# A change to a kernel

A Trainium2 kernel in Tile. Each change is traced through the code before it is run; then its result is given, and at the end why.

## The inputs

From the reference program:

~~~python
D_MODEL = 1024
BATCH = 1
SEQ = 1024
DEPTH = 2
GRID_W = 64
CTX_LEN = 256
N_MIXERS = 4
Q_BLOCK = 128
ROPE_BASE = 10000.0
EPS = 1e-6
NEG_INF = -1e30
GQA_HEADS = 16
GQA_KV_HEADS = 4
GQA_HEAD_DIM = 64
MLA_HEADS = 16
MLA_NOPE_DIM = 64
MLA_ROPE_DIM = 32
MLA_V_DIM = 64
MLA_Q_LORA = 384
MLA_KV_LORA = 256
DIFF_HEADS = 8
DIFF_HEAD_DIM = 64
NA_HEADS = 16
NA_HEAD_DIM = 64
NA_ROWS = 8
NA_COLS = 16
NA_QROWS = Q_BLOCK // GRID_W
FFN_DIM = 2816
kernel_name = 'hybrid_prefix_dit_trunk'
_drawn_inputs = setup_inputs
def setup_inputs(seed: int = 0) -> dict:
    key = jax.random.key(seed)
    ks = iter(jax.random.split(key, 32))
    D = D_MODEL
    def nrm(shape, scale=1.0):
        return jax.random.normal(next(ks), shape, jnp.float32) * scale
    def gain(shape):
        return 1.0 + nrm(shape, 0.02)
    la, lb, lc, ld = (len(range(m, DEPTH, N_MIXERS)) for m in range(N_MIXERS))
    gqa_in = (GQA_HEADS + 2 * GQA_KV_HEADS) * GQA_HEAD_DIM
    mla_in = MLA_Q_LORA + MLA_KV_LORA + MLA_ROPE_DIM
    return {
        'x': nrm((BATCH, SEQ, D)),
        'c': nrm((BATCH, D)),
        'ctx': nrm((BATCH, CTX_LEN, D)),
        'c_ctx': nrm((D,)),
        'ada_w': nrm((DEPTH, D, 6 * D), 0.5 * D ** -0.5),
        'ada_b': nrm((DEPTH, 6 * D), 0.02),
        'norm1_g': gain((DEPTH, D)),
        'norm2_g': gain((DEPTH, D)),
        'ffn_w_up': nrm((DEPTH, D, 2 * FFN_DIM), D ** -0.5),
        'ffn_conv_w': nrm((DEPTH, 3, 2 * FFN_DIM), 3 ** -0.5),
        'ffn_conv_b': nrm((DEPTH, 2 * FFN_DIM), 0.02),
        'ffn_w_down': nrm((DEPTH, FFN_DIM, D), FFN_DIM ** -0.5),
        'gqa_w_in': nrm((la, D, gqa_in), D ** -0.5),
        'gqa_q_norm_g': gain((la, GQA_HEAD_DIM)),
        'gqa_k_norm_g': gain((la, GQA_HEAD_DIM)),
        'gqa_w_out': nrm((la, GQA_HEADS * GQA_HEAD_DIM, D), (GQA_HEADS * GQA_HEAD_DIM) ** -0.5),
        'mla_w_in': nrm((lb, D, mla_in), D ** -0.5),
        'mla_q_norm_g': gain((lb, MLA_Q_LORA)),
        'mla_kv_norm_g': gain((lb, MLA_KV_LORA)),
        'mla_w_uq': nrm((lb, MLA_Q_LORA, MLA_HEADS * (MLA_NOPE_DIM + MLA_ROPE_DIM)), MLA_Q_LORA ** -0.5),
        'mla_w_ukv': nrm((lb, MLA_KV_LORA, MLA_HEADS * (MLA_NOPE_DIM + MLA_V_DIM)), MLA_KV_LORA ** -0.5),
        'mla_w_out': nrm((lb, MLA_HEADS * MLA_V_DIM, D), (MLA_HEADS * MLA_V_DIM) ** -0.5),
        'diff_w_in': nrm((lc, D, 3 * D), D ** -0.5),
        'diff_lambda': nrm((lc, 4, DIFF_HEAD_DIM), 0.1),
        'diff_subln_g': gain((lc, 2 * DIFF_HEAD_DIM)),
        'diff_w_out': nrm((lc, D, D), D ** -0.5),
        'na_w_in': nrm((ld, D, 3 * D), D ** -0.5),
        'na_rpb': nrm((ld, NA_HEADS, 2 * NA_ROWS - 1, 2 * NA_COLS - 1), 0.05),
        'na_w_out': nrm((ld, D, D), D ** -0.5),
        'final_norm_g': gain((D,)),
    }
def setup_inputs(seed=0):
    import zlib
    import numpy as np
    out = dict(_drawn_inputs(seed))
    spreads = {}
    factors = {'ctx': 5.872,
     'norm1_g': 8.0,
     'norm2_g': 6.404,
     'ffn_conv_b': 6.96,
     'gqa_q_norm_g': 8.0,
     'gqa_k_norm_g': 8.0,
     'mla_q_norm_g': 8.0,
     'mla_kv_norm_g': 8.0,
     'final_norm_g': 2.922}
    for name, (base, spread) in spreads.items():
        noise = np.random.default_rng([zlib.crc32(name.encode()), seed]).standard_normal(out[name].shape)
        drawn = base * np.exp(spread * noise) if base else spread * noise
        out[name] = jnp.asarray(drawn.astype(out[name].dtype))
    for name, factor in factors.items():
        out[name] = (out[name] * factor).astype(out[name].dtype)
    return out
~~~

## The kernel

This version passes the check below. Parts that the changes do not touch are left out, as marked.

~~~python
import heapq
import numpy as np
from contextlib import ExitStack
import concourse.bass as bass
import concourse.tile as tile
from concourse import mybir
from concourse.masks import make_identity
F32 = mybir.dt.float32
F32R = mybir.dt.float32r
BF16 = mybir.dt.bfloat16
AF = mybir.ActivationFunctionType
ALU = mybir.AluOpType
# ... lines 13 to 15 left out
P = 128
D = 1024
NX = 1024
NC = 256
NT = NX + NC
DC = D // P
GRID_W = 64
EPS = 1e-6
MROW_WAIT = 2.5
TAIL_WAIT = 4.0
PO_WAIT = 0.3
# ... lines 27 to 32 stand in the diff
DOWN1 = 13.5
ADA0 = (0, 3)
ADAP = 6.0
ADA1P = 12.0
PACE1 = 0.9
PIN = ("act", "dve", "pool")
PINB = ()
CTXW = 4.0
SILW = 3.5
PAIRS = (4,)
FFN = 2816
FC = FFN // P
ROPE_BASE = 10000.0
XB = [(0, 512, 0), (512, 1024, 0)]
CB = [(1024, 1280, 1)]
SPLIT = ((0, NX), (NX, NT))
# ... lines 49 to 56 left out
class Wide:
    def __init__(self, x, c):
        self.x, self.c = x, c
    def __getitem__(self, idx):
# ... lines 61 to 63 left out
        a, b = cols.start or 0, NT if cols.stop is None else cols.stop
# ... lines 65 to 68 left out
class Emitter:
# ... lines 70 to 74 left out
    def spawn(self, gen, delay=0.0):
        self.n += 1
        heapq.heappush(self.q, (self.now + delay, self.n, gen))
        self._run()
# ... lines 79 to 102 left out
def build(ctx, tc, A, out):
    nc = tc.nc
    class Engine:
        def __init__(self, name, eng):
            self.name, self.eng = name, eng
        def __getattr__(self, op):
            fn = getattr(self.eng, op)
# ... lines 110 to 115 left out
    em = Emitter()
    cp = ctx.enter_context(tc.tile_pool(name="const", bufs=1))
    wp = ctx.enter_context(tc.tile_pool(name="weights", bufs=3))
    bp = ctx.enter_context(tc.tile_pool(name="blocks", bufs=30))
    sp = ctx.enter_context(tc.tile_pool(name="small", bufs=3))
    ps = ctx.enter_context(tc.tile_pool(name="psum", bufs=2, space=PSUM))
    dr = ctx.enter_context(tc.tile_pool(name="dram", bufs=1, space=DRAM))
# ... lines 123 to 140 left out
    def pp(dt=F32):
        return bp.tile([P, 1024], dt, tag="pp", name=nm("pp"), bufs=4)
    def s2(dt=F32):
        return bp.tile([P, 512], dt, tag="s2", name=nm("s2"), bufs=4)
    def pD():
        return ps.tile([P, 1024], F32, tag="D", name=nm("psD"), bufs=2)
# ... lines 147 to 150 left out
    def load(dst, src):
        return tc.keep_in_program_order(nc.sync.dma_start(dst, src))
    def store(dst, src):
        nc.sync.dma_start(dst, src)
    def f(ap):
        return ap.bitcast(F32)
    def mm(o, l, r, start=True, stop=True, tp=None, more=False):
        n = r.shape[-1]
        if r.dtype == F32:
            c = max(4 * n, 4 * l.shape[-1]) / 2400.0 * (1.0 if tp is None else 0.5 if l.shape[-1] == 64 else 0.28)
        elif r.dtype == F32R:
# ... lines 162 to 195 left out
    order = [("w_in", 8, 1024), ("w_in", 9, 1024)]
# ... lines 197 to 239 left out
    def mm3(o, wh, wl, xh, xl, first=True, last=True, more=False):
        mm(o, wh, xh, first, False, more=more)
        mm(o, wh, xl, False, False, more=more)
        mm(o, wl, xh, False, last, more=more)
    def gemm(o, w, K, xh, xl, t0, t1, woff=0, wst=P, M=P, ks=None):
        wh, wl = w
# ... lines 246 to 249 left out
    def ada_group(i, g, pace):
# ... lines 251 to 258 left out
        acc = None
        for k in range(DC):
            raws, nxt = nxt, (fetch(k + 1) if pace == 0 and k + 1 < DC else None)
            yield pace
            acc = acc or pB()
# ... lines 264 to 280 left out
    def ada_slow(i, pace):
        for g in range(3):
            tot = blk()
            for k in range(0, DC, 2):
# ... lines 285 to 291 left out
                acc = pB()
# ... lines 293 to 314 left out
    class Norm:
# ... lines 316 to 325 left out
        def add(self, src, t0, t1, c=None):
            n = t1 - t0
            if t0 not in self.acc:
                self.acc[t0] = s2()
                act.activation(self.acc[t0][:, :n], src[:, t0:t1], AF.Square)
            else:
                sq = s2()
                act.activation(sq[:, :n], src[:, t0:t1], AF.Square)
                eng = pool if self.spread and self.cnt[t0] % 2 else dve
                eng.tensor_tensor(self.acc[t0][:, :n], self.acc[t0][:, :n], sq[:, :n], ALU.add)
            self.cnt[t0] += 1
        def finish(self, t0, t1, kind, wait=1.5):
            assert self.cnt[t0] == self.C
            n = t1 - t0
            nt = n // P
            acc = self.acc.pop(t0)
            yield wait
            ss = pB()
            for i in range(nt):
                mm(ss[:, i:i + 1], acc[:, i * P:(i + 1) * P], ones[:, 0:1])
            r = rstd(ss[:, :nt], nt, self.inv)
            bc = s4()
            dve.tensor_copy(bc[:, :n].rearrange("p (a b) -> p a b", b=P),
                            r[:, :nt].unsqueeze(2).to_broadcast([P, nt, P]))
            yield 1.8
            rb = pB()
            for i in range(nt):
                tr(rb[:, i * P:(i + 1) * P], bc[:, i * P:(i + 1) * P])
            yield 0.2
            before = self.order[:self.order.index(t0)]
            while not self.gate() or any(self.done[b] < self.C for b in before):
                yield 0.3
            for c in self.seq(t0):
                self.produce(c, t0, t1, kind, rb[:, :n])
                self.done[t0] += 1
                yield self.pace * n / 512
        def ready(self, t0, c=None):
            return self.done[t0] > (self.C - 1 if c is None else c)
    def modulated(src, i, which, blocks, w=NT):
# ... lines 365 to 367 left out
        def produce(c, t0, t1, kind, rb):
# ... lines 369 to 382 left out
            eng = dve if c % 2 else pool
            eng.tensor_tensor(hl[c][:, t0:t1], t[:, :n], f(hh[c][:, t0:t1]), ALU.subtract)
        return Norm(DC, 1.0 / D, blocks, produce), hh, hl
    def halves(norm_src, i, which, blocks):
        src = norm_src
        full = len(blocks) == 3
        st = {}
        H = dict(hh=[None] * DC, hl=[None] * DC, T=[None] * 4)
        gh, gl = [], []
        tt, tu = [None] * 4, [None] * 4
        def cut(hi, lo, t, eng):
            act.copy(hi, t)
            eng.tensor_tensor(lo, t, f(hi), ALU.subtract)
# ... lines 396 to 434 left out
        norm = Norm(DC, 1.0 / D, blocks, produce)
        norm.order = [0, NX, 512] if full else [0, 512]
        norm.seq = lambda t0: (0, 4, 1, 5, 2, 6, 3, 7) if t0 == 512 else range(DC)
        return norm, H
    def proj_ps(full=True):
# ... lines 440 to 442 left out
        if full:
            bl.append((b[:, 0:256], NX, NT))
        return d, b, bl
    def first_tiles(norm, keys, hh, hl, blocks, full, done):
        wts = [weight(*k) for k in keys]
        pss = [proj_ps(full) for _ in keys]
        for bi, (t0, t1, _) in enumerate(blocks):
            for k in range(DC):
                em.until(lambda: norm.ready(t0, k))
# ... lines 452 to 455 left out
    def unit_max(u, pace):
        nq, full = u["nq"], u["full"]
# ... lines 458 to 461 left out
        for h in range(2):
            kap = u["ak"][h]
            for qp in range(0, nqt, 2):
                bc = pB()
                for dq in range(2):
                    qap = u["aq"][h][:, (qp + dq) * P:(qp + dq + 1) * P]
                    mm(bc[:, dq * 256:(dq + 1) * 256], qap, kap[:, NX:NT])
                dst = mx[:, h * nqt + qp:h * nqt + qp + 2, 2] if full else m[:, h * nqt + qp:h * nqt + qp + 2]
                dve.reduce_max(dst, bc.rearrange("p (a b) -> p a b", a=2), axis=AX.X)
                yield pace
                if full:
                    for dq in range(2):
                        qap = u["aq"][h][:, (qp + dq) * P:(qp + dq + 1) * P]
                        for j in range(2):
                            b = pB()
                            mm(b, qap, kap[:, j * 512:(j + 1) * 512])
                            dve.reduce_max(mx[:, h * nqt + qp + dq, j:j + 1], b, axis=AX.X)
                            yield pace
        if full:
            dve.reduce_max(m, mx, axis=AX.X)
# ... lines 482 to 484 left out
        dve.scalar_tensor_tensor(mb[:, :w, 1], m[:, :w], -1.0, mb[:, :w, 0], ALU.mult, ALU.subtract)
# ... lines 486 to 490 left out
        for h in range(2):
            act.copy(u["mrow"][h], pr[32 * h:32 * h + 2, :nq])
# ... lines 493 to 499 left out
    def weigh(u, po, pt, kc, first, last):
        nq = u["nq"]
        for h in range(2):
            mm(po[64 * h:64 * h + 64, :nq], u["v"](h, kc), pt[:, h * nq:(h + 1) * nq], first, last, tp=(0, 64 * h))
    def tail(u, po, acc, wait):
# ... lines 505 to 507 left out
        act.copy(o[:, :nq], po[:, :nq])
        yield wait
        pss = pB()
        for h in range(2):
            mm(pss[64 * h:64 * h + 64, :nq], ones, acc[:, h * nq:(h + 1) * nq], tp=(0, 64 * h))
# ... lines 513 to 519 left out
    def ctx_unit(make, scale):
# ... lines 521 to 527 left out
        for kc in (8, 9):
            S = pB()
            scores(u, S, kc)
            pt = pp()
            act.activation(pt[:, :2 * nq], S[:, :2 * nq], AF.Exp, scale=scale)
            pts.append(pt)
# ... lines 534 to 539 left out
    class Attention:
        def __init__(self, makes, scale, pace):
            self.makes, self.scale, self.pace = makes, scale, pace
            self.n = len(makes)
            self.units = [dict() for _ in makes]
        def prep(self, i):
            while i and "prepped" not in self.units[i - 1]:
                yield 0.5
            yield from self.makes[i](self.units[i])
            self.units[i]["prepped"] = True
        def maxima(self):
            for u in self.units:
# ... lines 552 to 554 left out
        def start(self, prep):
            self.units[0]["wait"] = MROW0
            em.spawn(self.prep(0) if prep else self.maxima())
        def run(self, extra=None):
            em.spawn(self.prep(1))
            pend = None
            def flush():
                u, po, pt, i, last = pend
                weigh(u, po, pt, i, i == 0, last)
                if i == 0:
                    u["p0"] = pt
                elif i == 1:
                    u["acc"] = s4()
                    pool.tensor_tensor(u["acc"], u.pop("p0"), pt, ALU.add)
                elif i in PAIRS:
                    u["pair"] = pt
# ... lines 571 to 577 stand in the diff
                em.until(lambda: "ready" in u)
                if i + 2 < self.n:
                    em.spawn(self.prep(i + 2), 1.0)
                if extra:
                    extra(i)
                po = None
                for k in range(10):
                    S = pD()
                    scores(u, S, k)
                    pt = pp()
                    act.activation(pt, S, AF.Exp, scale=self.scale)
                    if pend is not None:
                        flush()
                    po = po if po is not None else pB()
                    pend = (u, po, pt, k, k == 9)
            flush()
    def out_proj(i, wname, oh, ol, xsrc, blocks, norm, w, avail, xs, spill=None, ahead=None):
        full = w == NT
        gx = []
        def evac(oc, bi, d, b):
            t0, t1, kind = blocks[bi]
            o = d[:, t0:t1] if t0 < NX else b[:, 0:256]
            x = xs[oc]
            dve.scalar_tensor_tensor(x[:, t0:t1], o, ADA[i][:, 16 + oc, kind:kind + 1], x[:, t0:t1],
                                     ALU.mult, ALU.add)
            norm.add(x, t0, t1)
            if spill is not None:
                em.spawn(keep(oc, t0, t1))
        def keep(oc, t0, t1):
            yield 2.0
            if spill[oc] is None:
                spill[oc] = dr.tile([P, w], F32, name=f"xr{i}_{oc}")
            store(spill[oc][:, t0:t1], xs[oc][:, t0:t1])
        for pair in range(4):
            ocs = (2 * pair, 2 * pair + 1)
            wts, pss = [], []
            if pair == 3 and ahead:
                em.spawn(ahead(), 1.0)
            for oc in ocs:
                xs[oc] = wide(gx, F32, full)
                load(xs[oc][:, :NX], xsrc[oc][:, :NX])
                if full:
                    load(xs[oc][:, NX:], xsrc[oc][:, NX:])
# ... lines 621 to 623 left out
            if pair == 0:
                for k0, k1 in ((0, DC - 1), (DC - 1, DC)):
                    for j in range(2):
                        for bi, (t0, t1, _) in enumerate(blocks):
# ... lines 628 to 630 left out
                            if k1 == DC:
                                evac(ocs[j], bi, *pss[j][:2])
            elif pair < 3:
                for j in range(2):
                    for bi, (t0, t1, _) in enumerate(blocks):
                        gemm(pss[j][2][bi][0], wts[j], DC, oh, ol, t0, t1)
                        evac(ocs[j], bi, *pss[j][:2])
            else:
                for t0 in norm.order:
                    bi = [b[0] for b in blocks].index(t0)
                    t0, t1, kind = blocks[bi]
                    for j in range(2):
                        gemm(pss[j][2][bi][0], wts[j], DC, oh, ol, t0, t1)
                        evac(ocs[j], bi, *pss[j][:2])
                    em.spawn(norm.finish(t0, t1, kind))
    def ffn(i, xs, norm, hh, hl, blocks, w, after, side=None):
        full = w == NT
# ... lines 648 to 654 left out
        def gate(c, part, u, gh, gl):
# ... lines 656 to 659 left out
            act.copy(gh, u[0])
            yield 1.0
            pool.tensor_tensor(gl, u[0], f(gh), ALU.subtract)
# ... lines 663 to 674 left out
        def down_evac(oc, o, t0, t1, kind):
            x = xs[oc][:, t0:t1]
            dve.scalar_tensor_tensor(x, o, ADA[i][:, 40 + oc, kind:kind + 1], x, ALU.mult, ALU.add)
        def down_block(c, wt, oc, t0, t1, kind):
            o = pB()[:, :t1 - t0]
            gh, gl = gs[c][t0 // NX]
            b0, b1 = t0 % NX, t0 % NX + t1 - t0
            a = slice(oc * P, (oc + 1) * P)
            mm3(o, wt[0][:, a], wt[1][:, a], gh[:, b0:b1], gl[:, b0:b1])
# ... lines 684 to 688 left out
        for c in range(FC):
# ... lines 690 to 696 left out
            if c == 0:
# ... lines 698 to 700 left out
                for t0, t1, kind in blocks:
                    outs = [ds[t][:, t0:t1] if t0 < NX else cps[:, t * 256:(t + 1) * 256] for t in range(2)]
                    for k, t in ([(k, t) for k in range(DC) for t in range(2)] if t0 < NX else
                                 [(k, t) for t in range(2) for k in range(DC)]):
                        em.until(lambda: norm.ready(t0, k))
# ... lines 706 to 741 left out
        after.spread = True
        wd = weight(f"w_dn{i}", c)
        em.until(lambda: len(gs[c]) == (2 if full else 1))
        for t0, t1, kind in blocks:
# ... lines 746 to 751 left out
    def lohalf(t):
        return f(t[:, 512:1024])
    def cut(t, src, eng):
        act.copy(t[:, 0:512], src)
        eng.tensor_tensor(t[:, 512:1024], src, f(t[:, 0:512]), ALU.subtract)
    class Up:
        PR = dict(P1=("A11", "B11"), P2=("A12", "B21"), P3=("S4", "B22"), P4=("A22", "T4"), P5=("S1", "T1"),
                  P6=("S2", "T2"), P7=("S3", "T3"), Q1=("A21", "B11"), Q2=("A22", "B21"),
                  V1=("A11", 0), V2=("A12", 4), G1=("A21", 0), G2=("A22", 4))
        def __init__(self, i, norm, H, full):
# ... lines 762 to 765 left out
            self.gscr = [dr.tile([P, 3584], F32, name=f"g{i}_{p}") for p in range(FC // 2)]
            self.cscr = [dr.tile([P, NC], F32, name=f"gc{i}_{c}") for c in range(FC)] if full else None
        def load(self, c, j):
            if c >= FC:
                return
            o, w, t = self.ops[c], self.w, "rb" if j else "ra"
            o[t] = pp() if j else wtile("wraw", F32)
            load(o[t][:, 0:512], w[c][:, j * 512:j * 512 + 512])
            load(o[t][:, 512:1024], w[FC + c][:, j * 512:j * 512 + 512])
# ... lines 775 to 778 left out
        def sums(self, c):
            a11, a12, a21, a22 = (self.quad(c, n) for n in ("A11", "A12", "A21", "A22"))
            dve.tensor_tensor(a22, a21, a22, ALU.add)
            dve.tensor_tensor(a21, a11, a21, ALU.subtract)
            dve.tensor_tensor(a11, a22, a11, ALU.subtract)
            dve.tensor_tensor(a12, a12, a11, ALU.subtract)
        def split(self, c, n, eng=None):
# ... lines 786 to 793 left out
        def mov(self, name, k):
            H = self.H
# ... lines 796 to 806 left out
        def step(self, c, n, k):
            s = self.st[c]
            wn, xn = self.PR[n]
            w = self.ops[c][wn]
            wh, wl = w[:, k * P:(k + 1) * P], w[:, 512 + k * P:512 + (k + 1) * P]
# ... lines 812 to 827 left out
            more = n in ("P6", "P7", "P4", "P3")
# ... lines 829 to 874 left out
        def conv(self, c, which):
# ... lines 876 to 890 left out
            scr = self.gscr[c // 2]
            g0, g1 = self.st[c - 1].pop("oval"), s.pop("oval")
            dve.tensor_tensor(x[:, 512:1024], g1[:, 512:1024], g0[:, 512:1024], ALU.subtract)
            dve.tensor_tensor(g0[:, 512:1024], g0[:, 512:1024], g0[:, 0:512], ALU.subtract)
            dve.tensor_tensor(x[:, 0:512], g1[:, 512:1024], g0[:, 512:1024], ALU.subtract)
# ... lines 896 to 901 left out
            dve.tensor_tensor(g1[:, 0:512], g1[:, 0:512], x[:, 0:512], ALU.subtract)
            yield 1.0
            store(scr[:, 3072:3584], g1[:, 0:512])
        def ahead(self):
            self.load(0, 0)
            self.load(0, 1)
# ... lines 908 to 914 left out
        def run(self, tail):
            em.until(lambda: "go" in self.ops[0])
            ctx = self.full
            seq = [[(0, "P1")], [(0, "P2")], [(0, "Q1")], [(0, "Q2")]]
            seq += ctx * [[(0, "V1")], [(0, "V2")], [(0, "G1")], [(0, "G2")]]
            seq += [[(1, "P1")]] + ctx * [[(1, "V1")]] + [[(0, "P6"), (0, "P5")], [(0, "P7")], [(0, "P3")]]
            for c in range(1, FC + 1):
                if c > 1 and c < FC:
                    seq += [[(c, "P1")]] + ctx * [[(c, "V1")]]
                if c > 1:
                    seq += [[(c - 1, "P3")]] + ctx * [[(c - 1, "G1")]] + [[(c - 1, "P4")]] + ctx * [[(c - 1, "G2")]]
                if c < FC:
                    seq += [[(c, "P6")], [(c, "P5")], [(c, "P2")]] + ctx * [[(c, "V2")]] + [[(c, "P7")]]
            late = None
            for g in seq:
                if g[0] == (2, "P1"):
                    pinned.update(PIN)
                self.before(*g[0])
                if g[0] == (FC - 1, "P7" if ctx else "P1"):
                    em.spawn(tail())
                for k in range(4):
                    for c, n in g:
                        self.step(c, n, k)
                if late:
                    self.after(*late)
                    late = None
                for c, n in g:
                    if n == "P1" and ctx and c:
                        late = c, n
                    else:
                        self.after(c, n)
        def before(self, c, n):
            sp = self.split
            if c == 0:
                if n == "P1":
                    sp(0, "A21")
                    self.sums(0)
                elif n == "P2":
                    sp(0, "S2")
                    sp(0, "S1")
                elif n == ("V2" if self.full else "Q1"):
                    sp(0, "S3")
                    sp(0, "S4")
                    self.load(1, 0)
                    self.load(1, 1)
                elif n == ("G2" if self.full else "Q2"):
                    sp(1, "A11")
                elif n == "P6":
# ... lines 963 to 966 left out
                    self.sums(1)
                elif n == "P7":
                    sp(1, "S2")
                elif n == "P3":
                    sp(1, "S1")
                return
            if n == "P1" and c > 1:
# ... lines 974 to 977 left out
            elif n == "P3" and c + 1 < FC:
                self.sums(c + 1)
                sp(c + 1, "S2")
            elif n == "P4" and c + 1 < FC:
                sp(c + 1, "S1")
            elif n == "P6":
                sp(c, "S3")
                self.load(c + 1, 0)
            elif n == "P2":
                sp(c, "S4")
                self.load(c + 1, 1)
            elif n == "P7":
                sp(c + 1, "A11")
    class Down:
        ORDER = (("P1", "A11", 0), ("P2", "A12", 1024), ("P4", "A22", 3072), ("P5", "S1", 512), ("P6", "S2", 2048),
                 ("P7", "S3", 2560), ("P3", "S4", 1536))
        NP = FC // 2
        def __init__(self, i, up, xr, xs, after):
            self.i, self.up, self.xr, self.xs, self.norm = i, up, xr, xs, after
            self.w = A[f"w_dn{i}"]
# ... lines 998 to 1004 stand in the diff
        def raw(self, p, j, half):
            if self.R[p][j] is None:
                self.R[p][j] = wtile("wraw", F32) if self.full and p + j == 0 else blk()
            load(self.R[p][j][:, half * 512:half * 512 + 512], self.w[2 * p + j][:, half * 512:half * 512 + 512])
# ... lines 1009 to 1015 stand in the diff
                    load(f(t[:, 256:512]), self.up.cscr[p])
                    if p >= 4 and p < 12:
                        k = p % 4
                        if k == 0:
                            self.xc = s4()
                        self.xs[p - 4] = Wide(self.xs[p - 4], self.xc[:, k * 256:k * 256 + 256])
# ... lines 1022 to 1032 stand in the diff
                    load(self.xs[oc], self.xr[oc][:, 0:NX])
                self.fetched += 1
# ... lines 1035 to 1041 stand in the diff
                        cut(t, r[:, j * 512:j * 512 + 512], (pool, dve)[j])
                    g = self.gop[q, p]
                    act.copy(g[:, 0:256], f(g[:, 256:512]))
# ... lines 1045 to 1051 stand in the diff
                    a11, a21, a12, a22 = (r[:, a:a + 512] for r in (r0, r1) for a in (0, 512))
                    dve.tensor_tensor(a22, a21, a22, ALU.add)
# ... lines 1054 to 1063 stand in the diff
            yield 8.0
            self.cuts(1)
        def run(self, hook=None):
            pinned.clear()
            pinned.update(PINB)
            X = Y = None
            for s, (q, p) in enumerate(self.steps):
                if hook and (q, p) == (6, 5):
# ... lines 1072 to 1104 stand in the diff
                for h in range(2):
                    mm3(Z[j][:, h * 256:h * 256 + 256], w[h][:, j * P:(j + 1) * P],
                        w[h][:, 512 + j * P:512 + (j + 1) * P], g[:, 0:256], g[:, 256:512], c == 0 and h == 0,
                        c == FC - 1, True)
                if c == FC - 1:
                    for h in range(2):
                        oc = j + 4 * h
                        x = self.xs[oc][:, NX:NT]
# ... lines 1113 to 1125 stand in the diff
    xs = [wide(gx) for _ in range(DC)]
    hh, hl = [None] * DC, [None] * DC
    modA = cp.tile([P, DC, 2], F32, name="modA01")
    def fetch_x(t0, t1):
        for c in range(DC):
            load(xs[c][:, t0:t1], A["xT"][c * P:(c + 1) * P, t0:t1])
    def squares(t0, t1):
        n = t1 - t0
        acc = s2()
        for c in range(DC):
            sq = s2() if c else acc
            act.activation(sq[:, :n], xs[c][:, t0:t1], AF.Square)
            if c:
                dve.tensor_tensor(acc[:, :n], acc[:, :n], sq[:, :n], ALU.add)
        return acc
    def spread(acc, t0, t1):
# ... lines 1142 to 1144 left out
        for i in range(nt):
            mm(ss[:, i:i + 1], acc[:, i * P:(i + 1) * P], ones[:, 0:1])
        r = rstd(ss[:, :nt], nt, 1.0 / D)
# ... lines 1148 to 1153 left out
    def scaled(rb, t0, t1, *cs):
        for c in cs:
            dve.tensor_tensor(xs[c][:, t0:t1], rb, xs[c][:, t0:t1], ALU.mult)
    def shifted(c, t0, t1, kind):
# ... lines 1158 to 1160 left out
        act.activation(hh[c][:, t0:t1], xs[c][:, t0:t1], AF.Identity, scale=sa, bias=sb)
        pool.tensor_scalar(t[:, :n], xs[c][:, t0:t1], sa, sb, ALU.mult, ALU.add)
        dve.tensor_tensor(hl[c][:, t0:t1], t[:, :n], f(hh[c][:, t0:t1]), ALU.subtract)
    halfs = {}
    def fetch_a(h, *ks):
        for k in ks:
            r = s4()
            load(r.rearrange("p (a b) -> p a b", a=2),
# ... lines 1169 to 1179 left out
    def ada_half(h):
        sb = s2()
        act.copy(sb, halfs.pop(h))
# ... lines 1183 to 1209 left out
    wts = [ws["parts"].pop(j) for j in range(2)]
# ... lines 1211 to 1216 left out
        t0, t1, _ = ALLB[bi]
# ... lines 1218 to 1222 left out
    acc = squares(512, NX)
# ... lines 1224 to 1227 left out
    rb = spread(acc, 512, NX)
# ... lines 1229 to 1233 left out
    fetch_x(NX, NT)
# ... lines 1235 to 1242 left out
    acc = squares(NX, NT)
# ... lines 1244 to 1248 left out
    load(cos0, A["cs0"][0])
    load(sin0, A["cs0"][1])
    for c in range(4, DC):
        shifted(c, 512, NX, 0)
    rb = spread(acc, NX, NT)
    scaled(rb, NX, NT, *range(DC))
    first(1, 4, 5, 6, 7)
    for c in range(DC):
        shifted(c, NX, NT, 1)
# ... lines 1258 to 1283 left out
        for t0, t1 in ((0, 512), (512, 1024), (1024, 1280)):
# ... lines 1285 to 1315 left out
        for t0, t1 in SPLIT:
# ... lines 1317 to 1319 left out
        for t0, t1 in SPLIT:
# ... lines 1321 to 1323 left out
    def unit0(c, t0, t1):
        def make(u):
# ... lines 1326 to 1334 left out
            if t0 < NX:
                q = s2()[:, :nq]
                ta, tb = s4(F32R), s4(F32R)
                a1, a2, b1, b2 = ta[:, :nq], ta[:, nq:], tb[:, :nq], tb[:, nq:]
            else:
                q = blk()[:, :nq]
                t = blk(F32R)
                a1, a2, b1, b2 = (t[:, x * nq:(x + 1) * nq] for x in range(4))
# ... lines 1343 to 1362 left out
    def ctx_side(i):
        if i == 0:
            em.spawn(ada_slow(1, ADA1P))
        if i % 2 == 1:
            c = i // 2
            def run():
                yield from ctx_unit(unit0(c, NX, NT), 0.125)
                cdone[c] = True
# ... lines 1371 to 1375 left out
    def values():
        wv = [weight("w_v", j) for j in range(2)]
        for tp in range(5):
            b = pB()
            for t in (2 * tp, 2 * tp + 1):
                o = b[:, (t % 2) * 256:(t % 2) * 256 + 256]
                for k in range(DC):
                    wh, wl = wv[k // 4]
# ... lines 1384 to 1395 left out
        for o, t0, t1 in bl:
# ... lines 1397 to 1400 left out
        for prep, at in ((True, PREP0), (False, START0)):
# ... lines 1402 to 1406 left out
    units = att.units
    xs = [None] * DC
    def avail0(k):
        return "done" in units[2 * k] and "done" in units[2 * k + 1] and k in cdone
    norm, H = halves(xs, 0, 2, ALLB)
    xr = [None] * DC
    up = Up(0, norm, H, True)
    out_proj(0, "w_out0", oh, ol, [A["xT"][c * P:(c + 1) * P, :] for c in range(DC)], ALLB, norm, NT, avail0, xs,
             xr, up.ahead)
    xs = [None] * DC
    norm1, hh1, hl1 = modulated(xs, 1, 1, ALLB)
    norm1.order = [0, NX, 512]
# ... lines 1419 to 1424 left out
    norm, hh, hl = norm1, hh1, hl1
# ... lines 1426 to 1436 left out
    def gained(C, inv, gname, blocks, w):
# ... lines 1438 to 1440 left out
        def produce(c, t0, t1, kind, rb):
# ... lines 1442 to 1445 left out
            eng = pool if c % 2 else dve
# ... lines 1447 to 1455 left out
        for t0, t1, kind in ALLB:
# ... lines 1457 to 1461 left out
    def rope_tile():
        wt = weight("m_rope", None)
        d, b, bl = proj_ps()
        for o, t0, t1 in bl:
            gemm(o[0:32], wt, DC, hh, hl, t0, t1, wst=32, M=32)
        k = wide(gkv)
        act.copy(k[0:32, :NX], d[0:32])
        act.copy(k[0:32, NX:], b[0:32, :256])
        kr.append(k)
    first_tiles(norm, [("m_in", 3), ("m_in", 4)], hh, hl, ALLB, True, kv_done)
    for j in range(3):
# ... lines 1473 to 1475 left out
        for t0, t1, kind in XB:
            gemm(d[:, t0:t1], wt, DC, hh, hl, t0, t1)
            act.copy(cq[j][:, t0:t1], d[:, t0:t1])
            cqn.add(cq[j], t0, t1)
            if j == 2:
                em.spawn(cqn.finish(t0, t1, kind, 1.5))
# ... lines 1482 to 1487 left out
    def key_rope():
# ... lines 1489 to 1500 left out
        for t0, t1 in SPLIT:
            act.copy(krh[0:32, t0:t1], kr[0:32, t0:t1])
        yield 2.5
        for j in range(NK):
            for t0, t1 in SPLIT:
                act.copy(KH[j][64:96, t0:t1], kr[0:32, t0:t1])
                pool.tensor_tensor(KL[j][64:96, t0:t1], kr[0:32, t0:t1], f(krh[0:32, t0:t1]), ALU.subtract)
# ... lines 1508 to 1510 left out
    def quad_prep(Q):
# ... lines 1512 to 1514 left out
        for tp in range(5):
            b = pB()
            for t in (2 * tp, 2 * tp + 1):
                ts = slice(t * P, (t + 1) * P)
                for k in range(2):
                    sl = slice(k * 256, k * 256 + 256)
                    mm3(b[:, (t % 2) * 256:(t % 2) * 256 + 256], kvh[k][:, ts], kvl[k][:, ts],
                        wt[0][:, sl], wt[1][:, sl], k == 0, k == 1)
            for j in range(2):
                act.copy(vs[j][:, tp * 256:tp * 256 + 256].rearrange("p (t e) -> p t e", t=2),
# ... lines 1525 to 1529 left out
        for t in range(2):
# ... lines 1531 to 1533 left out
            act.copy(qr[:, s], d)
# ... lines 1535 to 1542 left out
            act.copy(rh[:, s], qr[:, s])
        state["v"], state["qr"], state["rh"] = vs, qr, rh
    def pair_prep(p):
# ... lines 1546 to 1548 left out
        for t0, t1, kind in ALLB:
# ... lines 1550 to 1552 left out
            for h in range(2):
                s = (2 * p + h) % NK
                src = b[64 * h:64 * h + 64, :n]
                act.copy(KH[s][0:64, t0:t1], src)
                dve.tensor_tensor(KL[s][0:64, t0:t1], src, f(KH[s][0:64, t0:t1]), ALU.subtract)
# ... lines 1558 to 1561 left out
    def unit1(p, t0, t1):
        def make(u):
# ... lines 1564 to 1569 left out
            for h in range(2):
# ... lines 1571 to 1574 left out
                act.copy(qh[0:64], d[r, :])
                act.copy(qh[64:96], f(rh[j:j + 32, t0:t1]))
                dve.tensor_tensor(ql[0:64], d[r, :], f(qh[0:64]), ALU.subtract)
                pool.tensor_tensor(ql[64:96], qr[j:j + 32, t0:t1], f(rh[j:j + 32, t0:t1]), ALU.subtract)
# ... lines 1579 to 1582 left out
                mrow.append(qh[96:98])
                yield 1.0
            def out_cb(o):
                store(oscr[p][:, t0:t1], o)
            u.update(nq=t1 - t0, full=True, ak=ak, aq=aq, mrow=mrow, passes=passes,
                     v=lambda h, kc: v[:, kc * P + 64 * h:kc * P + 64 * h + 64], out=out_cb)
        return make
    em.spawn(key_rope())
    em.until(lambda: "rope" in state and all(kvn.ready(t0) for t0, _, _ in ALLB) and
             all(cqn.ready(t0) for t0, _, _ in XB))
# ... lines 1593 to 1599 stand in the diff
        for c in range(8):
            while not ("done" in units[2 * c] and "done" in units[2 * c + 1]):
                yield 0.5
            o = s4()
            load(o, oscr[c])
            a, l = blk(F32R), blk(F32R)
            act.copy(a, o)
            eng = pool if c % 3 == 2 else dve
# ... lines 1608 to 1614 stand in the diff
    up = Up(1, norm, H, False)
    out_proj(1, "w_out1", oh, ol, xscr, XB, norm, NX, lambda k: ol[k] is not None, xs, xr, up.ahead)
    outs = {}
    class Final(Norm):
        def add(self, src, t0, t1, c):
            super().add(src, t0, t1)
            act.activation(src[:, t0:t1], src[:, t0:t1], AF.Copy, scale=pcol("fin", c))
    def final(c, t0, t1, kind, rb):
        x = xo[c][:, t0:t1]
        if c % 3 == 2:
            if t0 not in outs:
                outs[t0] = s4()
                act.copy(outs[t0][:, :t1 - t0], rb)
            pool.tensor_tensor(x, x, outs[t0][:, :t1 - t0], ALU.mult)
# ... lines 1629 to 1635 stand in the diff
    up.run(down.ahead)
    down.run()
    em.drain()
def _wtiles(w, K):
    M = w.shape[1] // P
    return np.ascontiguousarray(w.reshape(K, P, M, P).transpose(2, 1, 0, 3).reshape(M, P, K * P))
def _cols(v):
    return v.reshape(-1, P).T
def _rope_angles(rot_dim):
    t = np.arange(NX)
# ... lines 1646 to 1651 left out
def _arrays(i):
# ... lines 1653 to 1664 left out
    for l in range(2):
        A[f"w_up{l}"] = _wtiles(i["ffn_w_up"][l], DC)
        A[f"w_dn{l}"] = np.ascontiguousarray(i["ffn_w_down"][l].reshape(FC, P, D))
# ... lines 1668 to 1679 left out
    parts = [_cols(i["norm1_g"][0]), _cols(i["norm1_g"][1]), _cols(i["norm2_g"][0]), _cols(i["norm2_g"][1]),
# ... lines 1681 to 1684 left out
    A["par"] = np.ascontiguousarray(np.concatenate(parts, axis=1))
# ... lines 1686 to 1702 left out
def kernel(**inputs):
# ... lines 1704 to 1710 left out
    out = nc.dram_tensor("out", (D, NX), F32, kind="ExternalOutput").ap()
# ... lines 1712 to 1715 left out
~~~

## The check

Each version is built for the chip and then run in the instruction-level simulator with its race detector on. The run must end, and the outputs must be finite and agree with the reference within bounds. A version can fail by a data race, a semaphore race, a deadlock, NaN or inf, wrong values, a read of memory that it has not written, or a refusal by the build. The simulator fills memory that was never written with NaN and refuses most reads of bytes that still belong to an earlier tile. Tile gives a tile its slot at its first write; tiles of one tag take their slots in the order in which the code first writes them, while other ready work may be reordered; a deadlock over slots is found when the kernel is built.

## Change 1, to the kernel above

~~~diff
--- before.py
+++ after.py
@@ -27,6 +27,9 @@
 PACE0 = 0.75
 START0 = 5
 VAT = 8
+ADDW = 0.7
+FETCHO = 14
+LASTDVE = (6, 7, 8, 9)
 PREP0 = 5
 MROW0 = 8.0
 ADABLK = False
@@ -571,7 +574,8 @@
                 else:
                     if "pair" in u:
                         dve.tensor_tensor(pt, pt, u.pop("pair"), ALU.add)
-                    pool.tensor_tensor(u["acc"], u["acc"], pt, ALU.add)
+                    eng = dve if u is self.units[-1] and i in LASTDVE else pool
+                    eng.tensor_tensor(u["acc"], u["acc"], pt, ALU.add)
                 if last:
                     em.spawn(tail(u, po, u["acc"], TAIL_WAIT))
             for i, u in enumerate(self.units):
@@ -998,7 +1002,8 @@
             self.R = [[None, None] for _ in range(self.NP)]
             self.wop, self.gop = {}, {}
             self.full = up.full
-            self.steps = [(n, p) for n in range(7) for p in range(self.NP)]
+            self.order = self.ORDER if self.full else self.ORDER[:6] + (("P3a", "S4", 1536), ("P3b", "S4", 1792))
+            self.steps = [(n, p) for n in range(len(self.order)) for p in range(self.NP)]
             if self.full:
                 self.steps[3 * self.NP:3 * self.NP] = [(7, c) for c in range(FC)]
             self.fetched = self.cutted = 0
@@ -1009,7 +1014,7 @@
         def fetch(self, n):
             while self.fetched < min(n, len(self.steps)):
                 q, p = self.steps[self.fetched]
-                if q == 7:
+                if q == 7 and self.full:
                     if p % 2 == 0:
                         self.raw(p // 2, 0, 1)
                     t = self.gop[q, p] = s2(F32R)
@@ -1022,11 +1027,12 @@
                         load(self.xs[p - 4][:, NX:NT], self.xr[p - 4][:, NX:NT])
                     self.fetched += 1
                     continue
-                name, wn, off = self.ORDER[q]
+                name, wn, off = self.order[q]
+                m = 256 if name[2:] else 512
                 if name in ("P1", "P2", "P4") or name == "P5" and not self.full:
                     self.raw(p, *dict(P1=(0, 0), P2=(1, 0), P4=(1, 1), P5=(0, 1))[name])
                 t = self.gop[q, p] = pp(F32R)
-                load(lohalf(t), self.up.gscr[p][:, off:off + 512])
+                load(f(t[:, m:2 * m]), self.up.gscr[p][:, off:off + m])
                 if 4 <= p < 8 and q < 2:
                     oc = 4 * q + p - 4
                     self.xs[oc] = blk()
@@ -1035,7 +1041,7 @@
         def cuts(self, n):
             while self.cutted < min(n, len(self.steps)):
                 q, p = self.steps[self.cutted]
-                if q == 7:
+                if q == 7 and self.full:
                     r = self.R[p // 2][p % 2]
                     self.wop[q, p] = ts = wtile("whi"), wtile("wlo")
                     for j, t in enumerate(ts):
@@ -1045,7 +1051,7 @@
                     dve.tensor_tensor(g[:, 256:512], f(g[:, 256:512]), f(g[:, 0:256]), ALU.subtract)
                     self.cutted += 1
                     continue
-                name, wn, off = self.ORDER[q]
+                name, wn, off = self.order[q]
                 r0, r1 = self.R[p]
                 t = self.wop[q, p] = wtile(("whi", "wlo")[self.cutted % 2])
                 if name == "P5":
@@ -1054,10 +1060,12 @@
                     dve.tensor_tensor(a21, a11, a21, ALU.subtract)
                     dve.tensor_tensor(a11, a22, a11, ALU.subtract)
                     dve.tensor_tensor(a12, a12, a11, ALU.subtract)
-                j, a = dict(P1=(0, 0), P2=(1, 0), P4=(1, 512), P5=(1, 512), P6=(0, 0), P7=(0, 512), P3=(1, 0))[name]
-                cut(t, self.R[p][j][:, a:a + 512], pool)
+                j, a = dict(P1=(0, 0), P2=(1, 0), P4=(1, 512), P5=(1, 512), P6=(0, 0), P7=(0, 512), P3=(1, 0))[name[:2]]
+                cut(t, self.R[p][j][:, a:a + 512], dve if name == "P3b" and p % 2 else pool)
                 g = self.gop[q, p]
-                cut(g, lohalf(g), dve)
+                m = 256 if name[2:] else 512
+                act.copy(g[:, 0:m], f(g[:, m:2 * m]))
+                dve.tensor_tensor(g[:, m:2 * m], f(g[:, m:2 * m]), f(g[:, 0:m]), ALU.subtract)
                 self.cutted += 1
         def ahead(self):
             self.fetch(2)
@@ -1072,33 +1080,63 @@
                     hook()
                 self.fetch(s + 1 + 3)
                 self.cuts(s + 1 + 2)
-                if q == 7:
+                if q == 7 and self.full:
                     if p == 0:
                         d = [pD(), pD()]
                         Z = [d[j // 2][:, (j % 2) * 512:(j % 2) * 512 + 512] for j in range(4)]
                     self.context(p, Z)
                     continue
-                name = self.ORDER[q][0]
+                name = self.order[q][0]
+                halved = not self.full and name[:2] in ("P5", "P3")
                 if p == 0:
                     if name == "P1":
                         Y = [pB() for _ in range(4)]
                     elif name in ("P2", "P4", "P5"):
                         d = [pD(), pD()]
                         X = [d[j // 2][:, (j % 2) * 512:(j % 2) * 512 + 512] for j in range(4)]
-                bank = Y if name in ("P1", "P6", "P7") else X
                 w, g = self.wop.pop((q, p)), self.gop.pop((q, p))
-                more = name in ("P6", "P7", "P3")
+                more = name[:2] in ("P6", "P7", "P3")
+                last = p == self.NP - 1
                 for j in range(4):
-                    mm3(bank[j], w[:, j * P:(j + 1) * P], w[:, 512 + j * P:512 + (j + 1) * P], g[:, 0:512],
-                        g[:, 512:1024], p == 0 and not more, p == self.NP - 1, more)
-                    if p == self.NP - 1:
-                        self.evac(name, j, bank[j])
-                if p == self.NP - 1 and name in ("P7", "P3"):
-                    t0 = 0 if name == "P7" else 512
-                    em.spawn(self.norm.finish(t0, t0 + 512, 0))
-                    if self.full and t0 == 0:
-                        em.spawn(self.norm.finish(NX, NT, 1))
+                    wh, wl = w[:, j * P:(j + 1) * P], w[:, 512 + j * P:512 + (j + 1) * P]
+                    if halved:
+                        for h in {"P5": (0, 1), "P3a": (0,), "P3b": (1,)}[name]:
+                            o = d[h][:, j * 256:j * 256 + 256]
+                            a, n = (h * 256, 512) if name == "P5" else (0, 256)
+                            mm3(o, wh, wl, g[:, a:a + 256], g[:, n + a:n + a + 256],
+                                name == "P5" and p == 0 and j % 2 == 0, last, True)
+                            if last:
+                                self.evac(name[:2], j, o, 512 + h * 256, 256)
+                    else:
+                        bank = Y if name in ("P1", "P6", "P7") else X
+                        mm3(bank[j], wh, wl, g[:, 0:512], g[:, 512:1024], p == 0 and not more, last, more)
+                        if last:
+                            self.evac(name, j, bank[j])
+                if last and name in ("P2", "P7", "P3", "P3a", "P3b"):
+                    em.spawn(self.sums(name))
             pinned.clear()
+        def sums(self, name):
+            N = self.norm
+            for j in range(4):
+                for oc, t0, n in self.parts(name, j):
+                    for b0, b1 in ((t0, t0 + n),) if self.full or n == 256 or t0 == 0 else ((512, 768), (768, 1024)):
+                        N.add(self.xs[oc], b0, b1, oc)
+                    if name == "P7":
+                        yield ADDW
+            if name == "P7":
+                em.spawn(N.finish(0, 512, 0))
+                if self.full:
+                    em.spawn(N.finish(NX, NT, 1))
+            elif name == "P3":
+                em.spawn(N.finish(512, 1024, 0))
+            elif name in ("P3a", "P3b"):
+                t0 = 512 if name == "P3a" else 768
+                em.spawn(N.finish(t0, t0 + 256, 0))
+            yield 0.0
+        def parts(self, name, j):
+            if name in ("P3a", "P3b"):
+                return [(j, 512 if name == "P3a" else 768, 256)]
+            return dict(P2=[(j, 0, 512)], P7=[(j + 4, 0, 512), (j + 4, 512, 512)], P3=[(j, 512, 512)])[name]
         def context(self, c, Z):
             w, g = self.wop.pop((7, c)), self.gop.pop((7, c))
             for j in range(4):
@@ -1113,13 +1151,12 @@
                         dve.scalar_tensor_tensor(x, Z[j][:, h * 256:h * 256 + 256],
                                                  ADA[self.i][:, 40 + oc, 1:2], x, ALU.mult, ALU.add)
                         self.norm.add(self.xs[oc], NX, NT, oc)
-        def evac(self, name, j, o):
+        def evac(self, name, j, o, at=None, n=512):
             for oc, t0 in dict(P1=[(j, 0)], P2=[(j, 0)], P4=[(j + 4, 0)], P5=[(j + 4, 512)], P6=[(j, 512)],
                                P7=[(j + 4, 0), (j + 4, 512)], P3=[(j, 512)])[name]:
-                x = self.xs[oc][:, t0:t0 + 512]
+                t0 = t0 if at is None else at
+                x = self.xs[oc][:, t0:t0 + n]
                 dve.scalar_tensor_tensor(x, o, ADA[self.i][:, 40 + oc, 0:1], x, ALU.mult, ALU.add)
-                if name in ("P2", "P7", "P3"):
-                    self.norm.add(self.xs[oc], t0, t0 + 512, oc)
     ALLB = XB + CB
     ALLQ = [(NX, NT, 1)]
     gx = []
@@ -1593,7 +1630,6 @@
     att1 = Attention([unit1(p, t0, t1) for p in range(8) for t0, t1, _ in XB], 96.0 ** -0.5, PACE1)
     att1.start(True)
     att1.start(False)
-    att1.run()
     units = att1.units
     oh, ol = [None] * 8, [None] * 8
     def fetch_o():
@@ -1608,7 +1644,7 @@
             eng.tensor_tensor(l, o, f(a), ALU.subtract)
             oh[c], ol[c] = a, l
             yield 0.5
-    em.spawn(fetch_o())
+    att1.run(lambda i: em.spawn(fetch_o()) if i == FETCHO else None)
     xs = [None] * DC
     norm, H = halves(xs, 1, 2, XB)
     xr = [None] * DC
@@ -1629,7 +1665,7 @@
         else:
             dve.tensor_tensor(x, rb, x, ALU.mult)
         store(out[c * P:(c + 1) * P, t0:t1], x)
-    fnorm = Final(DC, 1.0 / D, XB, final)
+    fnorm = Final(DC, 1.0 / D, [(0, 512, 0), (512, 768, 0), (768, 1024, 0)], final)
     fnorm.pace = 0.3
     xo = [None] * DC
     down = Down(1, up, xr, xo, fnorm)
~~~

### Trace

1. Hunks in order.
   - Constants `ADDW`, `FETCHO`, `LASTDVE`.
   - `flush`: for the last unit, the `acc` add at i = 6..9 goes to dve (SBUF, tags s4 and pp).
   - `Down.__init__`: `self.order`; with `full` False it has 8 entries, so 88 steps.
   - `fetch`: `q == 7 and self.full`; load of width m from `gscr` (tag pp).
   - `cuts`: the same test, `name[:2]`, and a split at m.
   - `run`: P5, P3a and P3b use 256-column regions of `d` (tag D, 4 banks); norm adds move to `sums`, which uses `parts`.
   - `evac`: gains `at` and `n`, loses `norm.add`.
   - `att1.run` spawns `fetch_o` at i = 14 (tags s4, blk).
   - `fnorm` gets three blocks.

2. `flush`. Is dve legal on `acc` and `pt`? Both are SBUF tiles, already an operand pair for pool, and dve already adds into `pt` here (`dve.tensor_tensor(pt, pt, u.pop("pair"), ALU.add)`). The handover from pool (i = 5) to dve (i = 6) is a tracked dependency on `acc`. `self` is visible in the closure.

3. Step numbering. Does q = 7 now mean two things? With `full` True the order has 7 entries, q 0..6, and context steps are (7, c). With `full` False q = 6 is P3a and 7 is P3b. All three branches test `q == 7 and self.full`, and `context` is reached only from that branch. The hook test (6, 5) does not matter for `down.run()`, which passes no hook.

4. Fetch of P3a and P3b. `name[2:]` is "a" or "b", so m = 256; for "P1" it is empty, so m = 512. P3a reads scr columns 1536:1792 and P3b 1792:2048, together the old S4 range 1536:2048. The load fills t[:, 256:512]; the cut writes hi to 0:256 and lo in place to 256:512. The matmul reads `g[:, n + a:n + a + 256]` with n = 256, a = 0: exactly 0:256 and 256:512. Nothing above 512 is read, so no unwritten bytes. For P5, a = 0 or 256, n = 512: hi 0:256 or 256:512, lo 512:768 or 768:1024, all written with m = 512.

5. Weights. P3a and P3b both map through `name[:2]` to R[p][1][:, 0:512], the a12 quadrant finished at P5. Does a second use collide with a rewrite? R tiles are loaded only at P1, P2, P4 and P5, so P3b sees the same bytes; the lifetime of 11 blk tiles grows by one phase. The 22 R tiles plus 8 `xs` are 30 blk, the tag's count, but all are first written before P6, and `final` takes only s4. No later blk write is printed for that phase.

6. Slots. `fetch(s + 4)` before step s leaves s..s+3 outstanding: 4 pp tiles against bufs=4. The step s matmuls need only tile s, which was written earlier, so the wait for tile s+4 is on earlier work. whi and wlo alternate as before.

7. PSUM flags. Region (h, j) is d[h] columns 256j; j = 0, 1 share one 2 KiB bank and j = 2, 3 the next. At P5, p = 0: j = 0 starts on d[0] and d[1] first banks, clearing the bits of the bank; j = 1 has first False, finds bits clear and overwrites; j = 2 starts the second banks; j = 3 overwrites. Could j = 1's start-less write come before j = 0's clear? The Trainium skill's PSUM page says matmuls complete in program order and allows `first_mm` only on the first group of a bank with disjoint columns; same-bank TensorE writes of a tile are kept in queue order. p = 1..10 accumulate, j = 0's bits stay set because j = 1 never clears.

8. P3a onto P5. P3a adds to d[0], P3b to d[1], without start, and the bits remain set. `d` is not rebound after P5 p = 0: P6, P7 and P3 are outside `("P2", "P4", "P5")`. The evacuation of j = 0 reads the bank that the matmul of j = 1 writes next; cross-engine accesses to one bank of a tile are serialised, so no collision.

9. Evac targets. P5 with at = 512 or 768 and n = 256 writes xs[j+4] over both halves across h. P3a, P3b write xs[j] at 512:768 and 768:1024. P6 wrote xs[j] 512:1024 earlier. All products reach the same columns as before.

10. Norm counts. Block 0: four adds at P2 and four at P7, 8. Blocks 512 and 768: at P7 the split `((512, 768), (768, 1024))` gives four each, then P3a or P3b adds four each, 8. With `full` True, P7 adds (512, 1024) whole, and P3 four more. `Final.add` scales x in place; does any later evac touch scaled columns? xs[j] 0:512 ends with P2, xs[j+4] with P7, xs[j] upper with P3: none.

11. Timing of the assert. The P7 sums take 8 yields of 0.7, 5.6 in all, while `finish(512)` asserts cnt == 8 after P3a. P3a is 11 × 4 × 3 = 132 matmuls of 256 columns; at one row per cycle of 2.4 GHz that is about 14 us. The F32R cost line is left out, but a cheaper charge than one cycle per column would be odd. Full P3 has twice that. The adds are therefore emitted first.

12. Other pools in the tail. s2 holds acc[0], acc[512], acc[768] and one `sq`: 4 of 4. Each `sq` frees after its add, which needs no later s2 tile. The four Y banks end with P7, before `finish` asks for `pB`. `before` in `finish` waits on blocks 0 then 512, each spawned earlier. The lines of `Norm.__init__` are left out; it is given the block list.

13. `fetch_o` during units 14 and 15. It writes up to 14 blk tiles (c = 0..6) before unit 15 ends; c = 7 waits for "done" of units 14 and 15. Could blk or s4 run out in a circle: o waits for a, a for unit 15's tiles, unit 15's `acc` for o's slot? The preparations for both last units were spawned at i = 12 and 13. Tiles of pair 6 fall free after unit 13. Which of K, V and q tiles are blk, and how many s4 slots exist, is in left-out lines; the total cannot be formed. With pair 7 alone left, 14 plus roughly a dozen stays under 30.

14. DRAM order: `load(o, oscr[c])` follows the store of a unit marked done, and `oh`, `ol` are defined before `att1.run`. `out_proj` still waits on `ol[k] is not None`.

15. Weighing. No printed line shows a fault. The riskiest new access is start-less accumulation at odd j, closed by `j % 2 == 0` clearing each bank first; the remaining risk is slot pressure from the early `fetch_o`, a deadlock. The forecast is a pass.

Verdict before the run: it passes the check (chance of passing: 80 in 100).

### Result

The version passed the check.

## Why change 1 passed

A near version deadlocked:

~~~text
DeadlockException: Deadlock detected!
Tile pp_1967_11683 (needed by I-11684, InstDMACopy from kernel.py::155) is waiting for a slot of tag 'pp' of pool 'blocks' (bufs=4); all of that tag's slots are held by pp_1957_11637, pp_1961_11671, pp_1963_11675, pp_1965_11679.
If the tiles on a line above must be live at the same time, raise bufs= for their tag or give some of them another tag.
  line 1748, in kernel: with tile.TileContext(nc) as tc, ExitStack() as ctx:
~~~

From that version to this one:

~~~diff
--- before.py
+++ after.py
@@ -1029,9 +1029,9 @@
                     continue
                 name, wn, off = self.order[q]
-                n = 256 if name[2:] else 512
+                m = 256 if name[2:] else 512
                 if name in ("P1", "P2", "P4") or name == "P5" and not self.full:
                     self.raw(p, *dict(P1=(0, 0), P2=(1, 0), P4=(1, 1), P5=(0, 1))[name])
                 t = self.gop[q, p] = pp(F32R)
-                load(f(t[:, n:2 * n]), self.up.gscr[p][:, off:off + n])
+                load(f(t[:, m:2 * m]), self.up.gscr[p][:, off:off + m])
                 if 4 <= p < 8 and q < 2:
                     oc = 4 * q + p - 4
@@ -1064,7 +1064,7 @@
                 cut(t, self.R[p][j][:, a:a + 512], dve if name == "P3b" and p % 2 else pool)
                 g = self.gop[q, p]
-                n = 256 if name[2:] else 512
-                act.copy(g[:, 0:n], f(g[:, n:2 * n]))
-                dve.tensor_tensor(g[:, n:2 * n], f(g[:, n:2 * n]), f(g[:, 0:n]), ALU.subtract)
+                m = 256 if name[2:] else 512
+                act.copy(g[:, 0:m], f(g[:, m:2 * m]))
+                dve.tensor_tensor(g[:, m:2 * m], f(g[:, m:2 * m]), f(g[:, 0:m]), ALU.subtract)
                 self.cutted += 1
         def ahead(self):
~~~

The easiest place to break was the loop bound in `fetch` and `cuts`. Each takes a parameter `n` and tests it again on every trip: `while self.fetched < min(n, len(self.steps))`. The new width must therefore live under another name, and `m = 256 if name[2:] else 512` does that, so `n` stays the caller's count. With `self.fetch(s + 1 + 3)`, steps s to s+3 are outstanding: at most four pp tiles in the seven-product phases, and `pp` has `bufs=4`.

The near version wrote `n = 256 if name[2:] else 512` inside that loop. After the first trip the bound became `min(512, len(self.steps))`, the whole step list (88 entries, or 99 with `full`). The first call, `self.fetch(2)` in `ahead`, then keeps allocating pp tiles before the code emits any matmul that would use them up. The message fits: a `pp` tile needed by an `InstDMACopy` waits while four `pp` tiles hold every slot. That this DMA is the load in `fetch` is likely; the message gives only its source line. `cuts` had the same overwrite, though `fetch` runs first.

The rule of four slots comes from the code and the message; the rebinding is plain Python. The other new risk, start-less accumulation into half banks, is closed by `name == "P5" and p == 0 and j % 2 == 0`, which agrees with the Trainium skill's PSUM page.

The trace in hindsight. The forecast was right. Step 6 carried the deciding count: four pp tiles against `bufs=4`. It took the bound `fetch(s + 4)` as given and did not test whether the loop body keeps `n`. Step 4 recorded that the width is m, without seeing that the name matters, so the nearest fault was passed by rather than closed.

Steps 7 and 8 closed the bank flags; recounted, j = 0 and 2 clear the four banks and j = 1 and 3 start on clear bits. Step 10's eight adds per block recount correctly.

Step 13 rested on left-out lines and a guess ("roughly a dozen"), step 11 partly on an unseen cost line, and step 12 on an unseen `Norm.__init__`. The pass settles that the build found no slot deadlock and that the simulated run ended with agreeing outputs; it settles nothing about the chip.

To carry over. When a change adds a local width inside a loop, check that its name is not a parameter that the loop's own condition reads again; here one rebinding turned a prefetch bound of a few tiles into the whole step list and exhausted a four-slot tag.
